# A change to a kernel

A Trainium2 kernel in raw Bass. Each change is traced through the code before it is run; then its result is given, and at the end why.

## The inputs

From the reference program:

~~~python
D_MODEL = 1024
BATCH = 1
SEQ = 256
DEPTH = 2
D_MIX = 2 * D_MODEL
SSD_WIDTH = D_MIX // 2
SSD_HEAD_DIM = 64
SSD_HEADS = SSD_WIDTH // SSD_HEAD_DIM
SSD_GROUPS = 2
SSD_STATE = 64
SSD_CONV = 4
SSD_CHUNK = 128
D_XBC = SSD_WIDTH + 2 * SSD_GROUPS * SSD_STATE
D_SSD_IN = SSD_WIDTH + D_XBC + SSD_HEADS
MLSTM_WIDTH = D_MIX // 4
MLSTM_HEAD_DIM = 128
MLSTM_HEADS = MLSTM_WIDTH // MLSTM_HEAD_DIM
MLSTM_CONV = 4
MLSTM_CHUNK = 128
D_MLSTM_IN = 2 * MLSTM_WIDTH + 2 * MLSTM_HEADS
RWKV_WIDTH = D_MIX // 4
RWKV_HEAD_DIM = 64
RWKV_HEADS = RWKV_WIDTH // RWKV_HEAD_DIM
RWKV_DECAY_RANK = 64
RWKV_AAA_RANK = 64
RWKV_GATE_RANK = 128
D_RWKV_IN = 3 * RWKV_WIDTH + RWKV_DECAY_RANK + RWKV_AAA_RANK + RWKV_GATE_RANK
D_IN = D_SSD_IN + D_MLSTM_IN + D_RWKV_IN
D_FF = 2816
FFN_HALF = 0.5
EPS = 1e-6
RWKV_GN_EPS = 64e-5
_first_inputs = first_inputs
_narrow_inputs = first_inputs
CTX_LEN = 256
GRID_W = 64
N_MIXERS = 2
FFN_DIM = 2816
N_FOURIER_GROUPS = 4
RET_HEADS = 4
N_MOD = 9
def setup_inputs(seed=0):
    out = dict(first_inputs(seed))
    for name, value in second_inputs(seed + 1).items():
        if name != "x":
            out[name + "_2"] = value
    return out
def setup_inputs(seed=0):
    import zlib
    import numpy as np
    out = dict(_drawn_inputs(seed))
    spreads = {}
    factors = {'ctx_2': 7.327,
     'c_ctx_2': 6.366,
     'ada_b_2': 8.0,
     'norm_g_2': 8.0,
     'final_g_2': 7.871,
     'four_b_2': 64.0,
     'ret_decay_2': 7.111}
    for name, (base, spread) in spreads.items():
        noise = np.random.default_rng([zlib.crc32(name.encode()), seed]).standard_normal(out[name].shape)
        drawn = base * np.exp(spread * noise) if base else spread * noise
        out[name] = jnp.asarray(drawn.astype(out[name].dtype))
    for name, factor in factors.items():
        out[name] = (out[name] * factor).astype(out[name].dtype)
    return out
~~~

## The kernel

This version passes the check below. Parts that the changes do not touch are left out, as marked.

~~~python
from contextlib import ExitStack
import numpy as np
import concourse.bass as bass
from concourse import mybir
F32 = mybir.dt.float32
F32R = mybir.dt.float32r
ALU = mybir.AluOpType
ACT = mybir.ActivationFunctionType
AX = mybir.AxisListType.X
P = 128
DECAY = float(np.exp(-0.5))
COLS1 = [("n1", 8), ("nm", 8), ("n2", 8), ("cw", 56), ("cb", 14), ("sn", 8), ("mn", 4), ("mu", 14),
         ("w0", 4), ("a0", 4), ("kk", 4), ("ka", 4), ("rk", 4), ("lw", 4), ("lb", 4)]
NCOL1 = sum(n for _, n in COLS1)
NCOLS = 2 * NCOL1 + 2 * 24 + 2 * 72 + 32
MASKS = ["ident", "tri", "ones", "negT", "neg", "bones", "l2", "l2t", "l4", "l8", "l16", "l32", "l64", "i2"]
RAW = 8
# ... lines 18 to 23 stand in the diff
        self.sem, self.n, self.at, self.counting = sem, 0, {}, True
class Part:
    def __init__(self, line, who):
        self.line, self.who = line, who
    def mark(self, *key):
        line = self.line
        line.n += 1
        if line.counting:
            line.at[(self.who, *key)] = line.at[(self.who, "end")] = line.n
        return line.sem, 1
    def __getitem__(self, key):
        key = (self.who, *key) if isinstance(key, tuple) else (self.who, key)
        return self.line.sem, self.line.at.get(key, 1) if self.line.counting else self.line.at[key]
    def ran(self):
        return (self.who, "end") in self.line.at
class Loads:
    def __init__(self, sem, count=1):
        self.sem, self.all = sem, (sem, 16 * count)
    def mark(self):
        return self.sem, 16
class Counting:
    def matmul(self, *a, **k):
        return self
    transpose = activation = tensor_tensor = tensor_scalar = scalar_tensor_tensor = tensor_copy = matmul
    tensor_reduce = reciprocal = memset = tensor_tensor_scan = dma_start = then_inc = matmul
class Engine:
    def __init__(self, eng, chained):
        self.eng, self.chained, self.seen, self.before = eng or Counting(), chained, {}, None
        self.counting = eng is None
    def wait_ge(self, sem, n):
        if n > self.seen.get(sem.name, 0):
            self.seen[sem.name] = n
            if not self.counting:
                self.eng.wait_ge(sem, n)
    def __call__(self):
        if self.chained and self.before:
            self.wait_ge(*self.before)
        return self.eng
    def mark(self, part, *key):
        inc = part.mark(*key)
        self.before = part.line.sem, part.line.n
        return inc
def mm(p, o, l, r, start=True, stop=True):
    return p().matmul(o, l, r, start=start, stop=stop, skip_group_check=True)
def mm3(p, o, wh, wl, xh, xl, start, stop):
    mm(p, o, wh, xh, start, False)
    mm(p, o, wh, xl, False, False)
    return mm(p, o, wl, xh, False, stop)
def bc(a, n):
    return a.unsqueeze(1).broadcast_to([a.shape[0], n, a.shape[1]])
def bl(a, n):
    return a.unsqueeze(2).broadcast_to([a.shape[0], a.shape[1], n])
def v256(b):
    return b[:, :].rearrange("p (a b) -> p a b", b=256)
def v128(b):
    return b[:, :].rearrange("p (a b) -> p a b", b=128)
def v64(b):
    return b[:, :].rearrange("p (a b) -> p a b", b=64)
def half(c):
    return slice((c % 2) * 256, (c % 2) * 256 + 256)
class Map:
    def __init__(self, nc, at, over=""):
        self.nc, self.at, self.name = nc, at, over
    def take(self, name, *shape, dt=F32):
        t = self.nc.alloc_sbuf_tensor_at(self.name + name, [P, *shape], dt, offset=self.at)
        self.at += (4 * int(np.prod(shape)) + 31) // 32 * 32
        assert self.at <= END
        return t[tuple(ALL for _ in range(len(shape) + 1))]
    def over(self, name):
        return Map(self.nc, self.at, self.name + name)
    def split(self, name, *shape):
        return self.take(name + "_h", *shape, dt=F32R), self.take(name + "_l", *shape, dt=F32R)
class Core:
    def __init__(self, nc, A, ctx):
        self.nc, self.A, self.ctx = nc, A, ctx
        self.lines, self.stages, self.order, self.opening = {}, {}, [], {}
        m = Map(nc, (nc.sbuf_base + LINE - 1) // LINE * LINE)
        at = [m.at + 8192 * i for i in range(5)] + [END - 8192 * (2 + i) for i in range(RAW - 5)]
        m.at = at[4] + 8192
        self.raw = [Map(nc, at[i]).take(f"raw{i}", 2048) for i in range(RAW)]
        self.far = at[3]
        self.lo = [Map(nc, at[i]).take(f"lo{i}", 2048, dt=F32R) for i in range(RAW)]
# ... lines 106 to 118 left out
        m.at = (m.at + LINE) // 256 * 256 + LINE
        self.free, self.end = m.at, END
        self.hi.append(Map(nc, m.at).take("hi2", 2048, dt=F32R))
# ... lines 122 to 132 left out
        self.xa = [self.xt[:, t, :] for t in range(2)]
# ... lines 134 to 142 left out
    def at(self, offset, name, *shape):
        return Map(self.nc, self.free + offset).take(name, *shape)
    def split(self, offset, name, *shape):
        return Map(self.nc, self.free + offset).split(name, *shape)
    def area(self, his=2):
        return Map(self.nc, self.free + (8192 if his == 3 else 0))
    def col(self, l, name, i=0, n=1):
        at = l * NCOL1
# ... lines 151 to 155 left out
    def plan(self):
# ... lines 157 to 159 left out
        for pos, name in enumerate(self.order):
# ... lines 161 to 180 left out
        for pos, name in enumerate(self.order):
            ends[name, self.phase[pos]] = pos
        first = 0
        for w, (s, n, r, width, pos) in enumerate(self.weights):
            if n == 0 and s.spare is not None:
                self.hi.append(s.spare)
                self.hislot.append((len(self.hi) - 1, None))
                self.early[next(i for i, n in enumerate(used) if n + 4 > w)].append(w)
# ... lines 189 to 200 left out
            if before is not None:
                t, _, _, _, free = self.weights[before]
                if self.phase[free] >= t.phases - t.tail:
                    free = ends[t.key, t.phases - 1]
                    if t is not s and free > first:
                        first = max(first, ends[s.key, 0])
                first = max(first, free)
                assert free < pos
                if free == first:
# ... lines 210 to 229 left out
        before = self.hislot[w][1]
# ... lines 231 to 240 left out
        for src, width, s, _, i, _, before in self.tiles:
# ... lines 242 to 252 left out
    def run(self, name, e, split=None):
        going = {}
        for pos, which in enumerate(self.order):
# ... lines 256 to 258 left out
            for w in self.early[pos] if split else ():
                split(e, w)
            next(going[which], None)
            for w in self.late[pos] if split else ():
                split(e, w)
class Stage:
    phases, his, places, since, tail, spare, his_first, near, hold = 1, 0, 0, (), 1, None, 0, 5, {}
    def __init__(self, K, kind, who, after=()):
        self.K, self.after, self.tiles, self.mine, self.last_of = K, after, {}, [], {}
# ... lines 268 to 283 left out
class Setup(Stage):
# ... lines 285 to 290 left out
        K, A = self.K, self.K.A
# ... lines 292 to 301 left out
        K, A = self.K, self.K.A
# ... lines 303 to 311 left out
    def vector(self, v):
        v().memset(self.K.st[:, 500:501], -0.5).then_inc(*v.mark(self.dv, "half"))
# ... lines 314 to 317 left out
    def gpsimd(self, g):
        g.wait_ge(*self.dv["half"])
# ... lines 320 to 334 left out
        K = self.K
# ... lines 336 to 350 left out
class Norm(Stage):
    idle = None
    def __init__(self, K, who, before, rows, hs, xs, o, scale, bias=None, mod=None, turn=None):
        super().__init__(K, "norm", who)
        self.before, self.rows, self.hs, self.scale, self.bias, self.mod = before, rows, hs, scale, bias, mod
        self.xs, self.o = xs, o
# ... lines 357 to 363 left out
        at = 2 * (j % 4) if len(self.rows) == 2 else 2 + 2 * (j % 3)
# ... lines 365 to 371 left out
    def tensor(self, p):
        K = self.K
# ... lines 374 to 379 left out
        p.wait_ge(*self.dv["xs", self.turn[-1]])
        for j, pair in enumerate(self.pairs):
            for m, (c, s) in enumerate(pair):
# ... lines 383 to 385 left out
                for t in range(2):
                    p.wait_ge(*(self.dv if c < 4 else self.ac)["xs", 2 * s + t])
                    x = p().transpose(b[:, t * 128:(t + 1) * 128], self.xs[:, 2 * s + t, c * 128:(c + 1) * 128], K.ident)
                x.then_inc(*p.mark(self.pe, "tr", j, m))
        yield
    def scalar(self, a):
        halves = [slice(0, 512), slice(512, 1024)]
        for i, t in enumerate(self.turn):
            for h, c in enumerate(halves):
                for s in self.before:
                    s.row(a, t, h)
                a().activation(self.xs[:, t, c], self.rows[t][:, c], ACT.Square, scale=1.0 / 32,
# ... lines 398 to 404 left out
        for j, pair in enumerate(self.pairs):
# ... lines 406 to 416 left out
            a().activation(self.hs[0][self.part(j)], self.out(j), ACT.Copy).then_inc(*a.mark(self.ac, "hi", j))
        yield
    def scaled_act(self, a, t):
        a.wait_ge(*self.po["r", t])
        a().activation(self.xs[:, t, 512:1024], self.rows[t][:, 512:1024], ACT.Copy,
                       scale=self.r[:, t:t + 1]).then_inc(*a.mark(self.ac, "xs", t))
    def scaled_dve(self, v, t):
        v.wait_ge(*self.po["r", t])
        v().tensor_scalar(self.xs[:, t, 0:512], self.rows[t][:, 0:512], self.r[:, t:t + 1], None,
                          ALU.mult).then_inc(*v.mark(self.dv, "xs", t))
    def vector(self, v):
        for i, t in enumerate(self.turn):
# ... lines 429 to 437 left out
        for j, pair in enumerate(self.pairs):
# ... lines 439 to 451 left out
        K, at = self.K, 8 * (3 * j + 1)
# ... lines 453 to 455 left out
    def low(self, v, j):
        v.wait_ge(*self.ac["hi", j])
        v().tensor_tensor(self.hs[1][self.part(j)], self.out(j), self.hs[0][self.part(j)].bitcast(F32),
# ... lines 459 to 474 left out
        K = self.K
# ... lines 476 to 490 left out
        K = self.K
# ... lines 492 to 511 left out
class Gated:
    def __init__(self, gates, rows, rot):
        self.gates, self.rows, self.rot = gates, rows, rot
    def vector(self, v, s, k, t, h, bank):
        c = slice(h * 512, (h + 1) * 512)
        o = self.rot[:, h, :]
        self.gates.done(v)
        v().tensor_tensor(o, bank[:, :], self.gates.gb[:, t // 2, c], ALU.mult).then_inc(*v.mark(s.dv, "out", k, t, h))
# ... lines 520 to 523 left out
class Half:
    gates = None
# ... lines 526 to 536 left out
class Ffn(Stage):
    def __init__(self, K, who, norm, finish, gu, down, parts, nt, rot, hf):
        super().__init__(K, "ffn", who)
        self.norm, self.finish, self.parts, self.nt = norm, finish, parts, nt
        self.his, self.places = (3, 8) if nt == 2 else (2, 7)
        self.rot, self.hf, self.tail, self.loads = rot, hf, nt, ()
        ph, j, n = 0, 0, 0
        self.groups, self.hold = [], {}
        for k, count in enumerate(parts):
# ... lines 546 to 565 left out
        at = 4 * (k % 2) + 2 * (j % 2)
# ... lines 567 to 573 left out
    def tensor(self, p):
        K, nt, N, hs, hf = self.K, self.nt, 128 * self.nt, self.norm.hs, self.hf
        self.enter(p)
        n, J = 0, 0
        for k, count in enumerate(self.parts):
            for j in range(count):
# ... lines 580 to 586 left out
                for h, o in enumerate(self.pair(k, J)):
                    for c in range(8):
                        if J == 0:
                            self.norm.ready(p, c)
                        x = mm3(p, o, wh[:, c, h, :], wl[:, c, h, :], hs[0][:, c, 0:N], hs[1][:, c, 0:N], c == 0, c == 7)
# ... lines 592 to 596 left out
            if k == 0 and self.finish.gates:
                p.wait_ge(*self.finish.gates.rows.ac["row"])
            for group in self.groups[k]:
# ... lines 600 to 605 left out
                for at, ((i, chunk), t) in enumerate(order):
# ... lines 607 to 612 left out
                    for h in range(2):
                        c = slice(h * 512, (h + 1) * 512)
                        x = mm3(p, self.back(k, t, h)[:, :], hf[0][:, j, rows], hf[1][:, j, rows], wh[:, c], wl[:, c],
# ... lines 616 to 627 left out
    def scalar(self, a):
        N = 128 * self.nt
# ... lines 630 to 633 left out
        for k, count in enumerate(self.parts):
            for j in range(count):
                s = self.rot[:, J % 3, :]
# ... lines 637 to 644 left out
                a().activation(self.hf[0][:, j, 0:N], s, ACT.Copy).then_inc(*a.mark(self.ac, "hi", J))
# ... lines 646 to 654 left out
    def vector(self, v):
        N = 128 * self.nt
        self.enter(v)
        J = 0
        for k, count in enumerate(self.parts):
            for j in range(count):
                s = self.rot[:, J % 3, :]
# ... lines 662 to 665 left out
                v().tensor_tensor(self.hf[1][:, j, 0:N], s, self.hf[0][:, j, 0:N].bitcast(F32),
# ... lines 667 to 678 left out
class RowNorm(Stage):
    phases = 2
    def __init__(self, K, who, before, gain, junk, src, result=None, ctx=None):
        super().__init__(K, "rows", who)
        self.before, self.gain, self.junk, self.src, self.result, self.ctx = before, gain, junk, src, result, ctx
# ... lines 684 to 692 left out
    def scalar(self, a):
        K = self.K
        for t in range(2):
            for h in range(2):
# ... lines 697 to 699 left out
                a().activation(self.junk[:, t, c], K.xa[t][:, c], ACT.Square, scale=1.0 / 32,
# ... lines 701 to 708 left out
    def vector(self, v):
        K = self.K
        v.wait_ge(*self.loaded.all)
        for t in range(2):
# ... lines 713 to 717 left out
            for h in range(2):
                c = slice(512 * h, 512 * h + 512)
                v().scalar_tensor_tensor(out=K.xa[t][:, c], in0=K.xa[t][:, c], scalar=r, in1=self.gain[:, c], op0=ALU.mult,
                                         op1=ALU.mult).then_inc(*v.mark(self.dv, "x", t, h))
            yield
    def store(self, sp):
        o = self.result.rearrange("o (t p) d -> t p (o d)", p=P)
        for t in range(2):
            for h in range(2):
                c = slice(512 * h, 512 * h + 512)
                sp.wait_ge(*self.dv["x", t, h])
                sp().dma_start(o[t][:, c], self.K.xa[t][:, c]).then_inc(*self.stored.mark())
        sp.wait_ge(*self.stored.all)
class Mixer:
    def __init__(self, K, l):
# ... lines 733 to 737 left out
        assert m.at == K.free + 10240
        self.hx = m.split(who + "hx", 8, 256)
        self.gl = m.take(who + "gl", 256)
        assert m.at == K.free + ROWS
        far = Map(K.nc, K.far)
# ... lines 743 to 746 left out
        self.ys = out.split("ys", 16, 256)
# ... lines 748 to 766 left out
        self.Xt = Map(K.nc, first).take(who + "Xt", 2, 1024)
        self.zt = Map(K.nc, first + 8192).take(who + "zt", 2, 1024)
        self.sw = Map(K.nc, first + 16384).take(who + "sw", 3, 4, 128)
        self.ot = Map(K.nc, first + 24576).take(who + "ot", 2, 512)
        rest = Map(K.nc, first + 28672).over(who + "rest")
# ... lines 772 to 780 left out
        xt, zt = (Map(K.nc, first + i).split(who + f"ys{i}", 4, 256) for i in (0, 8192))
# ... lines 782 to 797 left out
        self.l, self.M, self.norm = l, M, norm
# ... lines 799 to 810 left out
        A, l, small = self.K.A, self.l, self.M.small
# ... lines 812 to 816 left out
        K = self.K
# ... lines 818 to 829 left out
        K, us = self.K, self.M.us
# ... lines 831 to 841 left out
class Prep(Stage):
# ... lines 843 to 852 left out
    def tensor(self, p):
        K, M, ps = self.K, self.M, self.K.ps
        t1, A, D = M.t[1], self.ac, self.dv
# ... lines 856 to 858 left out
        for j, name in enumerate(("w", "a")):
            rows = slice(64 * j, 64 * j + 64)
            for c in range(4):
                mm(p, ps[2 * j + c // 2][:, half(c)], M.small[rows, c * 128:(c + 1) * 128],
# ... lines 863 to 872 left out
        for c in range(4):
            mm(p, ps[c // 2][:, half(c)], M.spread[0:8, c, :], M.t[2][0:8, 0, :]).then_inc(*p.mark(self.pe, "rn", c))
# ... lines 875 to 877 left out
        for c in range(4):
            mm(p, ps[2 + c // 2][:, half(c)], K.bones, M.t[3][:, c, :]).then_inc(*p.mark(self.pe, "rk", c))
        yield
        p.wait_ge(*D["kkn", 1])
        for q, name in enumerate(("v", "KR0", "abe", "k")):
# ... lines 883 to 905 left out
    def scalar(self, a):
        K, M, l, ps = self.K, self.M, self.l, self.K.ps
# ... lines 908 to 914 left out
        for c in range(4):
            a.wait_ge(*self.pe["w", c | 1])
            a().activation(M.sgw[:, c, :], ps[c // 2][:, half(c)], ACT.Sigmoid,
                           bias=K.col(l, "w0", c)).then_inc(*a.mark(self.ac, "w", c))
        yield
        for c in range(4):
            a.wait_ge(*self.pe["a", c | 1])
            a().activation(M.ab[:, c, :], ps[2 + c // 2][:, half(c)], ACT.Sigmoid,
# ... lines 923 to 943 left out
        K, M, l, ps = self.K, self.M, self.l, self.K.ps
# ... lines 945 to 1002 left out
class Inv(Stage):
# ... lines 1004 to 1007 left out
    def tensor(self, p):
        K, M, ps = self.K, self.M, self.K.ps
        E, D, A, G = self.pe, self.dv, self.ac, self.po
        self.enter(p)
        for T in range(2):
# ... lines 1013 to 1073 left out
            for i in range(2):
# ... lines 1075 to 1079 left out
                for h in range(8):
                    c, j = divmod(h, 2)
                    hs, os = slice(h * 64, (h + 1) * 64), slice(64 * j, 64 * j + 64)
                    mm(p, b[os, c * 128:c * 128 + 64], M.nT[rs, T * 8 + h, 0:64], M.bet[rs, T, hs])
                    mm(p, b[os, c * 128 + 64:c * 128 + 128], M.cht[rs, T, hs], M.vt[rs, T, hs], True, False)
                    x = mm(p, b[os, c * 128 + 64:c * 128 + 128], M.bet[rs, T, hs], M.nT[rs, T * 8 + h, 64:128],
# ... lines 1086 to 1089 left out
        K, M, ps = self.K, self.M, self.K.ps
# ... lines 1091 to 1114 left out
        K, M, ps, D = self.K, self.M, self.K.ps, self.dv
# ... lines 1116 to 1164 left out
        K, M, G = self.K, self.M, self.po
# ... lines 1166 to 1189 left out
class Scan(Stage):
# ... lines 1191 to 1196 left out
        K, M, ps, E, D = self.K, self.M, self.K.ps, self.pe, self.dv
# ... lines 1198 to 1248 left out
    def scalar(self, a):
        M, l = self.M, self.l
        self.enter(a)
        for i, nm in enumerate(("mlstm_wq", "mlstm_wk", "mlstm_wv")):
# ... lines 1253 to 1281 left out
        K, M, l, ps, E, D = self.K, self.M, self.l, self.K.ps, self.pe, self.dv
# ... lines 1283 to 1330 left out
        self.M, self.norm, self.prep = M, norm, prep
# ... lines 1332 to 1339 left out
        K, M, E, hx = self.K, self.M, self.pe, self.M.hx
# ... lines 1341 to 1383 left out
class RestOut(Stage):
    phases = 25
    def __init__(self, K, l, M, rest, inv):
        super().__init__(K, "rout", f"rout{l}")
# ... lines 1388 to 1390 left out
        K, M, E = self.K, self.M, self.rest.pe
# ... lines 1392 to 1426 left out
    def columns(self, c):
        return self.rest.bank(c // 2)[:, half(c)] if c < 10 else self.M.xm[:, c - 10, :]
    def vector(self, v):
        K, M, D = self.K, self.M, self.dv
# ... lines 1431 to 1452 left out
        v().tensor_scalar(M.nA, M.nA, -1.0, None, ALU.mult).then_inc(*v.mark(D, "A"))
# ... lines 1454 to 1457 left out
class Turned(Stage):
# ... lines 1459 to 1466 left out
    def turn_act(self, a, first, count, banks, name):
        for c in range(count):
            a.wait_ge(*self.pe["back", c // 2])
            a().activation(self.M.yc[first + c][0], self.K.ps[banks[c // 2]][:, half(c)], ACT.Copy,
                           scale=self.K.col(self.l, name, c)).then_inc(*a.mark(self.ac, "hi", c))
    def turn_dve(self, v, first, count, banks, name):
        for c in range(count):
            hi, lo = self.M.yc[first + c]
            v.wait_ge(*self.ac["hi", c | 1])
            v().scalar_tensor_tensor(out=lo, in0=self.K.ps[banks[c // 2]][:, half(c)], scalar=self.K.col(self.l, name, c),
                                     in1=hi.bitcast(F32), op0=ALU.mult, op1=ALU.subtract).then_inc(*v.mark(self.dv, "lo", c))
class Ssd(Turned):
# ... lines 1479 to 1488 left out
        K, M, ps, E, D, A = self.K, self.M, self.K.ps, self.pe, self.dv, self.ac
# ... lines 1490 to 1569 left out
    def scalar(self, a):
        K, M, ps, E, D, A = self.K, self.M, self.K.ps, self.pe, self.dv, self.ac
        self.enter(a)
        for n in range(4):
# ... lines 1574 to 1576 left out
            if n == 1:
                a.wait_ge(*D["en"])
                a().activation(self.wd, self.en, ACT.Exp).then_inc(*a.mark(A, "wd"))
                a().activation(self.xa1, self.acu[:, 16:32], ACT.Exp).then_inc(*a.mark(A, "xa"))
# ... lines 1581 to 1610 left out
        K, M, ps, E, D, A = self.K, self.M, self.K.ps, self.pe, self.dv, self.ac
# ... lines 1612 to 1659 left out
        K, M, T, g, q = self.K, self.M, n // 4, n // 2 % 2, n % 2
# ... lines 1661 to 1669 left out
    def add_across(self, v, g):
        M = self.M
        tmp, x = M.xw[:, g * 512:(g + 1) * 512], M.Xt[:, 1, g * 512:(g + 1) * 512]
        v.wait_ge(*self.ac["xa"])
# ... lines 1674 to 1679 left out
        K, M = self.K, self.M
# ... lines 1681 to 1697 left out
class Mlstm(Turned):
# ... lines 1699 to 1713 left out
    def tensor(self, p):
        K, M, ps, E, D, A = self.K, self.M, self.K.ps, self.pe, self.dv, self.ac
        xcc, xm, qT, kT, vt, Dm = M.xc[:, 10:14, :], M.xm, self.qT, self.kT, self.vt, self.Dm
        four = [slice(h * 128, (h + 1) * 128) for h in range(4)]
# ... lines 1718 to 1723 left out
        for T in range(2):
            for h in range(4):
                at = 4 * T + h
                mm(p, ps[4 + T][:, four[h]], M.nl[:, at:at + 1].broadcast_to([P, 128]), K.tri, True, False)
                x = mm(p, ps[4 + T][:, four[h]], M.li[:, at:at + 1].broadcast_to([P, 128]), K.ident, False, True)
# ... lines 1729 to 1740 left out
        for h in range(4):
            x = mm(p, ps[6][:, four[h]], xcc[:, h, 0:128], M.sw[:, 1, h, :])
        x.then_inc(*p.mark(E, "kt"))
        yield
        for T in range(2):
            p.wait_ge(*A["qk", 1 + T])
            for h in range(4):
                x = mm(p, ps[4 if T else 7][:, four[h]], xm[:, h, tok[T]], M.sw[:, 2, h, :])
# ... lines 1749 to 1756 left out
        for h in range(4):
            x = mm(p, ps[6][:, four[h]], M.kt[:, h, :], M.vw[:, h, :])
# ... lines 1759 to 1766 left out
        for T in range(2):
            p.wait_ge(*D["s", T])
            for h in range(4):
                x = p().transpose(ps[4 if T else 5][:, four[h]], Dm[T][:, h, :], K.ident)
# ... lines 1771 to 1776 left out
        for h in range(4):
            mm(p, ps[6][:, four[h]], qT[:, h, tok[1]], self.Cs[:, h, :])
# ... lines 1779 to 1801 left out
        K, M, ps, E, D, A = self.K, self.M, self.K.ps, self.pe, self.dv, self.ac
# ... lines 1803 to 1866 left out
        K, M, ps, E, D, A = self.K, self.M, self.K.ps, self.pe, self.dv, self.ac
# ... lines 1868 to 1948 left out
class MixOut(Stage):
# ... lines 1950 to 1965 left out
    def tensor(self, p):
        K = self.K
        yield
        p.wait_ge(*self.ssd.dv["lo", 7])
        for q in range(7):
            parts = [(q + i, c) for i in range(2 if q == 6 else 1) for c in range(2)]
            order = [(a, t) for t in range(2) for a in parts] if q == 6 else [(a, t) for a in parts for t in range(2)]
            for at, ((n, c), t) in enumerate(order):
# ... lines 1974 to 2011 left out
class Out(Stage):
# ... lines 2013 to 2021 left out
    def tensor(self, p):
        K, ys = self.K, self.ys
        self.enter(p)
        yield
        for q in range(7):
            parts = [(q + i, c) for i in range(2 if q == 6 else 1) for c in range(2)]
            order = [(a, t) for t in range(2) for a in parts] if q == 6 else [(a, t) for a in parts for t in range(2)]
            for at, ((n, chunk), t) in enumerate(order):
# ... lines 2030 to 2076 left out
class Fourier(Stage):
    his, phases, places, tail = 2, 15, 7, 4
    def __init__(self, K, who, before, l, rows, finish):
        super().__init__(K, "four", who)
        self.before, self.l, self.rows, self.finish = before, l, rows, finish
        self.Z, self.fs = K.at(0, "fZ", 2, 4, 257), K.split(16384, "fs", 8, 512)
        self.wx, self.d2, self.mid = K.at(67584, "fwx", 1024), K.at(63488, "fd2", 2, 512), K.at(71680, "fmid", 256)
        self.wxs = [Map(K.nc, K.free + at).take(f"fwx{at}", 1024, dt=F32R) for at in (12288, 67584)]
        self.hT, self.rot, self.d1 = K.at(72704, "fhT", 8, 256), K.at(80896, "frot", 2, 512), K.at(84992, "fd1", 2, 257)
        self.sines, self.fx = K.at(87104, "fsin", 2, 256), K.split(98304, "fx", 512)
        self.xs = [K.at(0, "fxs0", 2, 1024), K.at(90112, "fxs", 2, 1024)]
        self.ms, self.r = K.st[:, 0:4].rearrange("p (t h) -> p t h", h=2), K.st[:, 8:10]
        self.first, self.second = Loads(K.sem("four_first")), Loads(K.sem("four_second"), 2)
        for q, t in enumerate(back_tiles(K.A["four_w_2"], 0, 8)):
# ... lines 2091 to 2100 left out
    def tensor(self, p):
        K, E = self.K, self.pe
        yield
        for s in range(2):
            for i in range(21):
# ... lines 2106 to 2111 left out
                if i < 8:
                    for t in range(2):
                        p.wait_ge(*(self.dv if i < 4 else self.ac)["xs", s, t])
                        x = p().transpose(b[:, t * 128:(t + 1) * 128], self.xs[s][:, t, i * 128:(i + 1) * 128], K.ident)
# ... lines 2116 to 2121 left out
                else:
                    g = i - 16
                    p.wait_ge(*self.second.all)
                    for h in range(2 if g < 4 else 1):
                        for m in range(2):
                            if g < 4:
                                self.emptied(p, 21 * s + 8 + 4 * m + g)
                                z, o = self.Z[:, m, g, h * 128:(h + 1) * 128], b[:, half(h)]
                            else:
                                z, o = self.Z[:, m, :, 256], b[0:4, 0:256]
                            x = mm(p, o, z, self.d2[:, m, half(h)], m == 0, m == 1)
# ... lines 2133 to 2137 left out
        for q in range(4):
            wh, wl = (w.rearrange("p (c n) -> p c n", n=1024) for w in self.ready(p, q))
            order = [(jj, t) for jj in range(2) for t in range(4)] if q < 3 else [(jj, t) for t in range(4) for jj in range(2)]
            for at, (jj, t) in enumerate(order):
# ... lines 2142 to 2159 left out
    def scalar(self, a):
        K, E, A, l = self.K, self.pe, self.ac, self.l
# ... lines 2162 to 2165 left out
        for s in range(2):
            for i in range(21):
# ... lines 2168 to 2180 left out
                elif i >= 16:
# ... lines 2182 to 2188 left out
                    if g:
                        a.wait_ge(*self.dv["e", n - 1])
                        a().activation(self.fs[0][:, 2 * g - 2:2 * g, half(s)], self.rot[:, (g - 1) % 2, :].rearrange(
                            "p (a b) -> p a b", a=2), ACT.Copy).then_inc(*a.mark(A, "hi", s, g - 1))
                    if g == 4:
                        a.wait_ge(*self.dv["e", n])
                        a().activation(self.fx[0][0:5, half(s)], self.mid[0:5, :], ACT.Copy).then_inc(*a.mark(A, "hi", s, 4))
# ... lines 2196 to 2207 left out
    def squares(self, a, s):
        for t in range(2):
            for h in range(2):
                c = slice(512 * h, 512 * h + 512)
                self.before.row(a, 2 * s + t, h)
                a().activation(self.xs[s][:, t, c], self.rows[2 * s + t][:, c], ACT.Square, scale=1.0 / 32,
                               accum_out=self.ms[:, t, h:h + 1]).then_inc(*a.mark(self.ac, "sq", s, t, h))
    def norm_act(self, a, s):
        for t in range(2):
            a.wait_ge(*self.po["r", s, t])
            a().activation(self.xs[s][:, t, 512:1024], self.rows[2 * s + t][:, 512:1024], ACT.Copy,
                           scale=self.r[:, t:t + 1]).then_inc(*a.mark(self.ac, "xs", s, t))
    def vector(self, v):
        K, E, D, l = self.K, self.pe, self.dv, self.l
# ... lines 2222 to 2226 left out
        for s in range(2):
            for i in range(21):
                n = 21 * s + i
                if self.mine_dve(n):
# ... lines 2231 to 2237 left out
                    elif i < 20:
                        g = i - 16
                        u, sines, o = self.bank(n)[:, 0:256], self.sines[:, g % 2, :], self.rot[:, g % 2, :]
# ... lines 2241 to 2245 left out
                    else:
# ... lines 2247 to 2251 left out
                        fx = (slice(0, 5), half(s))
# ... lines 2253 to 2271 left out
    def low(self, v, s, g):
        fs = (ALL, slice(2 * g, 2 * g + 2), half(s))
        v.wait_ge(*self.ac["hi", s, g])
        v().tensor_tensor(self.fs[1][fs], self.rot[:, g % 2, :].rearrange("p (a b) -> p a b", a=2),
                          self.fs[0][fs].bitcast(F32), ALU.subtract).then_inc(*v.mark(self.dv, "lo", s, g))
    def norm_dve(self, v, s):
# ... lines 2278 to 2281 left out
        for t in range(2):
            v.wait_ge(*self.po["r", s, t])
            v().tensor_scalar(self.xs[s][:, t, 0:512], self.rows[2 * s + t][:, 0:512], self.r[:, t:t + 1], None,
                              ALU.mult).then_inc(*v.mark(self.dv, "xs", s, t))
# ... lines 2286 to 2297 left out
class Ret(Stage):
# ... lines 2299 to 2301 left out
        self.norm, self.yT = norm, yT
# ... lines 2303 to 2316 left out
    def project(self, p, h, kh):
        K, hs = self.K, self.norm.hs
        wh, wl = (w.rearrange("p (k n) -> p k n", k=4) for w in self.ready(p, 6 * h + kh))
        for m in range(2):
            for k in range(4):
# ... lines 2322 to 2324 left out
                mm3(p, K.ps[0][:, m * 256:(m + 1) * 256], wh[:, k, n0:n0 + 128], wl[:, k, n0:n0 + 128],
                    hs[0][:, kk, 0:256], hs[1][:, kk, 0:256], kk == 0 and m == 0, kk == 7)
        for m in range(2):
            if h == 0:
                self.norm.ready(p, 7 if m or kh else 3)
            for k in range(4):
                n0, kk = 256 + m * 128, 4 * kh + k
                x = mm3(p, K.ps[1 + m][:, :], wh[:, k, n0:n0 + 128], wl[:, k, n0:n0 + 128], hs[0][:, kk, :],
                        hs[1][:, kk, :], kk == 0, kk == 7)
        x.then_inc(*p.mark(self.pe, "tile", 6 * h + kh))
    def halves(self, p, h, kh, first, banks):
        K, hs, D, A, n = self.K, self.norm.hs, self.dv, self.ac, 6 * h + first + kh
        wh, wl = (w.rearrange("p (k n) -> p k n", k=4) for w in self.ready(p, n))
        for t, b in enumerate(banks):
# ... lines 2339 to 2345 left out
            for k in range(4):
                kk = 4 * kh + k
                x = mm3(p, K.ps[b][:, :], hs[0][:, kk, c], hs[1][:, kk, c], wh[:, k, :], wl[:, k, :], kk == 0, kk == 7)
        x.then_inc(*p.mark(self.pe, "tile", n))
    def tensor(self, p):
        K, ps, E, D, A = self.K, self.K.ps, self.pe, self.dv, self.ac
# ... lines 2352 to 2354 left out
        for h in range(4):
# ... lines 2356 to 2360 left out
            for tj in range(4):
                keys, c = self.qr[:, 1] if tj < 2 else self.qk[:, 2], slice(tj % 2 * 128, tj % 2 * 128 + 128)
                for m in range(2):
                    x = mm(p, ps[tj // 2][:, half(tj)], keys[:, m, c], self.qr[:, 0, m, :], m == 0, m == 1)
# ... lines 2365 to 2394 left out
        K, ps, E, D, A, C = self.K, self.K.ps, self.pe, self.dv, self.ac, self.K.A
# ... lines 2396 to 2436 left out
        K, ps, E, D, A = self.K, self.K.ps, self.pe, self.dv, self.ac
# ... lines 2438 to 2458 left out
            yield
            for q in range(2):
                v.wait_ge(*E["w", h, q])
                v().tensor_tensor(self.w[:, 2 * q:2 * q + 2], v256(ps[q]), self.M[:, 2 * q:2 * q + 2],
                                  ALU.mult).then_inc(*v.mark(D, "w", h, q))
            yield
            for t in range(2):
                v.wait_ge(*E["y", h, t])
                v().tensor_copy(y[:, t, :], ps[5 + t][:, :]).then_inc(*v.mark(D, "y", h, t))
            v().tensor_reduce(self.mu, y, AX, ALU.add).then_inc(*v.mark(D, "sum", h))
            v().tensor_scalar(self.mu, self.mu, 1.0 / 512, None, ALU.mult).then_inc(*v.mark(D, "mu", h))
            for t in range(2):
                v().tensor_scalar(y[:, t, :], y[:, t, :], self.mu[:, t:t + 1], None,
                                  ALU.subtract).then_inc(*v.mark(D, "yc", h, t))
            yield
            v.wait_ge(*self.po["r", h])
            for t in range(2):
                v.wait_ge(*A["g", h, t])
                v().scalar_tensor_tensor(out=y[:, t, :], in0=y[:, t, :], scalar=self.va[:, t:t + 1], in1=self.g[:, t, :],
                                         op0=ALU.mult, op1=ALU.mult).then_inc(*v.mark(D, "yn", h, t))
            yield
            yield
    def gpsimd(self, g):
        va = self.va
        self.enter(g)
        yield
        yield
        for h in range(4):
            for _ in range(4):
                yield
            g.wait_ge(*self.ac["sq", h, 1])
            g().tensor_scalar(va, va, 1.0 / 512, 1e-6, ALU.mult, ALU.add).then_inc(*g.mark(self.po, "ms", h))
            g().tensor_tensor(va, va, self.K.st[:, 500:501].broadcast_to([P, 2]), ALU.pow).then_inc(*g.mark(self.po, "r", h))
            yield
            yield
def network(K):
    A, order, stages = K.A, K.order, K.stages
    filled, rows_of = [0], []
    def put(name, stage):
        stages[name], stage.key = stage, name
        return stage
    def run(s):
        order.append(s.key)
    def fill(n=1):
        for _ in range(n):
            if filled[0] < Ada.phases:
                filled[0] += 1
                run(K.ada)
    def fill_to(tiles):
        while filled[0] < min(4 * tiles, Ada.phases):
            fill()
    def ffn(s, gates=(), late=0):
        gates = list(gates)
        for k, count in enumerate(s.parts):
            for j in range(count):
                run(s)
                if s.nt == 4:
                    fill(4)
                elif filled[0] or j > 3:
                    fill()
                if gates and j >= late:
                    run(gates.pop(0))
            for g in s.groups[k]:
                if len(g) == 1:
                    for _ in range(s.nt if g == s.groups[k][-1] else 1):
                        run(s)
                    if s.nt == 2:
                        fill(2)
    def join(s, *norms):
        norm = norms[-1]
        for t in range(s.tail):
            run(s)
            if len(norms) > 1:
                if t:
                    run(norm)
                run(norms[0])
            elif s.tail < 4 or t:
                run(norm)
        if s.tail == 4 or len(norms) > 1:
            run(norm)
# ... lines 2539 to 2549 stand in the diff
            for _ in range(3):
                run(norm)
            run(setup)
        else:
            join(before, norm)
        if (l, which) != (1, 2):
            ffn(s)
        return s
    def mixers(l, before):
        M = Mixer(K, l)
        norm = put(f"mn{l}", Norm(K, f"mn{l}", [before], K.xa, M.hx, K.at(ROWS, f"mn{l}xs", 2, 1024),
                                  K.at(ROWS + 8192, f"mn{l}no", 3, 512), lambda c, s: K.col(l, "nm", c)))
        norm.idle = 0, 14
        prw = put(f"prw{l}", ProjRw(K, l, M, norm))
        prep = put(f"prep{l}", Prep(K, l, M, prw))
        inv = put(f"inv{l}", Inv(K, l, M, prep))
        scan = put(f"scan{l}", Scan(K, l, M, inv))
        rest = put(f"rest{l}", Rest(K, l, M, norm, prep))
        ev = put(f"rout{l}", RestOut(K, l, M, rest, inv))
        ssd = put(f"ssd{l}", Ssd(K, l, M, scan, ev))
        ml = put(f"ml{l}", Mlstm(K, l, M, scan, ev, ssd))
        out = put(f"out{l}", MixOut(K, f"out{l}", M, rest, scan, ssd, ml, A["w_out"][l], Whole(K.xa)))
        def beside(s, *counts):
            for n in counts:
                run(s)
                for i in range(n):
                    run(rest)
        def conv(n=1):
            for _ in range(n):
                run(ev)
        join(before, norm)
        for _ in range(prw.phases):
            run(prw)
        for i in range(4):
            run(rest)
        beside(prep, 0, 4, 6, 6, 2, 4, 2, 0)
        beside(inv, 1, 1)
        conv()
        beside(inv, 1, 1)
        conv()
        beside(inv, 1, 2)
        conv()
        beside(inv, 1, 2)
        conv()
        beside(inv, 1, 1)
        conv()
        beside(inv, 1, 1)
        conv()
        beside(inv, 1, 2)
        conv()
        beside(inv, 2, 1)
        conv()
        beside(inv, 1, 1)
        for i in range(2):
            beside(inv, 1)
            conv()
            beside(inv, 1)
        beside(inv, 1, 1, 1)
        conv()
        beside(inv, 2, 2)
        conv()
        beside(inv, 3)
        beside(scan, 4)
        conv()
        beside(scan, 4)
        conv(2)
        beside(scan, 6)
        conv(7)
        beside(scan, 3, 3, 4, 4)
        conv()
        for i in range(10):
            run(rest)
        beside(scan, 10)
        conv(2)
        for s in "osmsmsmsmsmsmsmsmsmsmsmsmsmsmsmsmomomomomoo":
            run({"s": ssd, "m": ml, "o": out}[s])
        return out, [ssd, ml]
# ... lines 2627 to 2633 stand in the diff
                                    lambda c, v: K.mods[:, l, 24 * j + c, v:v + 1], (l, j), turn))
        if j == 0:
            rows_of.append(put(f"grow{l}", GateRows(K, l, norm, 6)))
        gates = put(name + "g", Gates(K, name + "g", [norm], rows_of[l], j, nt // 2, gb))
        s = put(name, Ffn(K, name, norm, Gated(gates, rows, K.at(fin, name + "fin", 2, 512)), A["ffn_gu_2"][l, j // 2],
                          A["ffn_w_down_2"][l, j // 2], parts, nt, K.at(rot, name + "rot", 3, N), hf))
        if spare:
            s.spare = Map(K.nc, K.free + spare).take(name + "hi", 2048, dt=F32R)
        return norm, [rows_of[l]] * (0 if j else 2) + [gates], s
    setup = put("set", Setup(K))
    K.setup, K.ada = setup, put("ada", Ada(K, setup))
    run(setup)
    K.opening = {0: 3, 1: 4}
    ct = Map(K.nc, K.end - 8192).take("ct", 2, 1024)
    both = K.xa + [ct[:, t, :] for t in range(2)]
    s = setup
# ... lines 2650 to 2660 stand in the diff
    join(s, rows1, norm)
    ffn(half, gates)
    gb, rot = K.at(49152, "four_gb", 2, 1024), K.at(59392, "four_fin", 2, 512)
    gates = put("fourgates", Gates(K, "fourg", [half], rows_of[0], 1, 2, gb))
    four = put("four", Fourier(K, "four", half, 0, both, Gated(gates, both, rot)))
    for s in (half, half, four, half, half, four, gates, four, four, four, four, four, four):
# ... lines 2667 to 2673 stand in the diff
    ffn(half, gates)
    fill_to(72)
    before = half
    norm, gates, half = half_ffn(1, 0, 4, [11, 11], both, before, 45056, 61440, (0, 16384), 90112, 32768, 38912,
                                 (45056, 67584), 69632)
    norm.idle = 0, 22
    join(before, norm)
    ffn(half, gates)
    yT, hs = K.at(8192, "retyT", 16, 256), K.split(24576, "reths", 8, 512)
    m = Map(K.nc, K.free + 57344)
    norm = put("retn", Norm(K, "retn", [half], both, hs, K.at(8192, "retxs", 4, 1024), K.at(57344, "retno", 3, 512),
                            lambda c, v: K.sct[:, c, v:v + 1], lambda c, v: K.mods[:, 1, 24 + c, v:v + 1], (1, 1)))
    ret = put("ret", Ret(K, "ret", norm, yT, ct, m))
    ret.spare = K.area().take("rethi", 2048, dt=F32R)
    assert m.at <= K.end - 2 * 8192, (m.at, K.end - 2 * 8192)
    ys = K.split(24576, "ys", 16, 256)
    gb, rot = K.at(57344, "retgb", 1, 1024), K.at(63488, "retfin", 2, 512)
    gates = put("retgates", Gates(K, "retg", [ret], rows_of[1], 1, 1, gb))
    rout = put("retout", Out(K, "retout", [ret], A["ret_w_out_2"][0], yT, ys, Gated(gates, K.xa, rot), 6))
    norm.idle = 0, 22
    join(half, norm)
    for _ in range(ret.phases):
        run(ret)
    for q in range(rout.phases - rout.tail):
# ... lines 2698 to 2704 stand in the diff
    join(rout, norm)
    ffn(half, gates)
    K.final = put("rows2", RowNorm(K, "rows2", [half], K.at(83968, "fg", 1024), K.at(53248, "junk2", 2, 1024), A["final_g_2"],
                                   K.out))
    half.loads = [K.final]
    for _ in range(half.tail):
        run(half)
        run(K.final)
def build(nc, A, out):
    with ExitStack() as ctx:
        K = Core(nc, A, ctx)
        K.out = out
        network(K)
        K.plan()
        for name in ("pe", "ac", "dv", "po"):
            program(K, name, None)
        K.start_over()
        block = ctx.enter_context(nc.Block())
        @block.sync
        def _(eng):
            sp = Engine(eng, False)
            K.setup.sync(sp)
            K.fetch(sp)
            K.final.store(sp)
        @block.tensor
        def _(eng):
            program(K, "pe", eng)
        @block.scalar
        def _(eng):
            program(K, "ac", eng)
        @block.vector
        def _(eng):
            program(K, "dv", eng)
        @block.gpsimd
        def _(eng):
            program(K, "po", eng)
def program(K, name, eng):
    e = Engine(eng, name != "pe")
    K.run(name, e, {"ac": K.split_hi, "dv": K.split_lo}.get(name))
def constants():
    f = np.float32
    i = np.arange(128)
    a, b = np.meshgrid(i, i, indexing="ij")
    ch = a // 64 == b // 64
    def level(n):
        h = n // 2
        return ((a // n == b // n) & (a % n < h) & (b % n >= h)).astype(f)
    m = dict(ident=np.eye(128), tri=a <= b, ones=np.ones((128, 128)), negT=np.where(a <= b, 0, -1e30),
             neg=np.where(b <= a, 0, -1e30), bones=ch, l2=level(2).T, l2t=level(2), l4=level(4), l8=level(8),
             l16=level(16), l32=level(32), l64=level(64), i2=np.hstack([np.eye(128)[:, :64] + np.eye(128)[:, 64:]] * 2))
    c = {"c_msk": np.stack([np.asarray(m[n], f) for n in MASKS], 1)}
    strict, incl = (ch & (a < b)).astype(f), (ch & (a <= b)).astype(f)
    c["c_mask2"] = np.stack([strict, incl], 1)
    c["c_scan"] = np.broadcast_to((np.arange(256) % 64 != 0).astype(f), (128, 256)).copy()
    n = np.arange(256)
    ang = 2 * np.pi * ((n[:, None] * n[None, :]) % 256) / 256
    C, S = np.cos(ang), np.sin(ang)
    d1 = np.concatenate([C[:, :128], S[:, :128], C[:, 128:129]], 1).astype(f)
    d2 = (np.concatenate([C, S], 1) / 256).astype(f)
    c["c_dft1"] = d1.reshape(2, 128, 257).transpose(1, 0, 2).copy()
    c["c_dft2"] = d2.reshape(2, 128, 512).transpose(1, 0, 2).copy()
    inv = (f(10000.0) ** (-np.arange(64, dtype=f) / f(64))).astype(f)
    row, colm = (n // 64).astype(f), (n % 64).astype(f)
    g = np.concatenate([row[:, None] * inv, colm[:, None] * inv], 1).astype(f)
    c["c_rope"] = np.stack([np.cos(g).T, np.sin(g).T], 1).astype(f)
    dif = n[None, :] - n[:, None]
    t = np.stack([np.concatenate([np.maximum(dif, 0), 256 + dif]), np.concatenate([np.maximum(-dif, 0), 256 - dif])])
    c["c_far"] = t.astype(f).reshape(2, 4, 128, 256).transpose(2, 0, 1, 3).copy()
    t = np.stack([dif >= 0, dif <= 0]).astype(f)
    c["c_which"] = t.reshape(2, 2, 128, 256).transpose(2, 0, 1, 3).copy()
    return c
def layout(x):
    col = lambda a: np.ascontiguousarray(a).reshape(-1, 128).T
    d = {}
    def tiles(w, n):
        m = w.shape[1] // n
        return np.ascontiguousarray(w.reshape(8, 128, m, n).transpose(2, 1, 0, 3)).reshape(m, 128, 8 * n)
    def gate_up(g, u):
        w = np.stack([g.reshape(8, 128, 22, 128), u.reshape(8, 128, 22, 128)])
        return np.ascontiguousarray(w.transpose(3, 2, 1, 0, 4)).reshape(22, 128, 2048)
# ... lines 2785 to 2809 left out
    for n in ("x", "mlstm_wq", "mlstm_wk", "mlstm_wv", "rwkv_w_up", "rwkv_a_up", "rwkv_g_up", "w_out", "ctx_2",
              "final_norm", "final_g_2", "ret_w_out_2"):
# ... lines 2812 to 2840 left out
    arrays, A = {}, {}
# ... lines 2842 to 2844 left out
        A[name] = nc.dram_tensor("in_" + name, a.shape, mybir.dt.from_np(a.dtype), kind="ExternalInput").ap()
# ... lines 2846 to 2849 left out
~~~

## The check

Each version is built for the chip and then run in the instruction-level simulator with its race detector on. The run must end, and the outputs must be finite and agree with the reference within bounds. A version can fail by a data race, a semaphore race, a deadlock, NaN or inf, wrong values, a read of memory that it has not written, or a refusal by the build. The simulator fills memory that was never written with NaN and refuses most reads of bytes that still belong to an earlier tile.

## Change 1, to the kernel above

~~~diff
--- before.py
+++ after.py
@@ -18,6 +18,7 @@
 ROWS = 27648
 END = 229248
 LINE = 128
+BEGINS = {"f10": 32, "f20": 96, "f11": 160, "f21": 224, "half12": 192, "half00": 32, "half02": 224, "half10": 0}
 ALL = slice(None)
 class Line:
     def __init__(self, sem):
@@ -2539,11 +2540,11 @@
         run(norm)
     def first(l, which, before, since=()):
         name, gain = f"f{which}{l}", "n1" if which == 1 else "n2"
-        norm = put(name + "n", Norm(K, name + "n", [before], K.xa, K.split(8192, name + "hs", 8, 256),
-                                    K.at(ROWS, name + "xs", 2, 1024), K.at(ROWS + 8192, name + "no", 3, 512),
+        norm = put(name + "n", Norm(K, name + "n", [before], K.xa, K.split(8192 + BEGINS[name], name + "hs", 8, 256),
+                                    K.at(ROWS + 256, name + "xs", 2, 1024), K.at(ROWS + 8192 + 256, name + "no", 3, 512),
                                     lambda c, s: K.col(l, gain, c)))
         s = put(name, Ffn(K, name, norm, Half(K.xa), A[f"ffn{which}_w_gate_up"][l], A[f"ffn{which}_w_down"][l], [22], 2,
-                          K.at(8192 + 16384, name + "rot", 3, 256), K.split(ROWS + 16384, name + "hf", 22, 256)))
+                          K.at(8192 + 16384 + 256, name + "rot", 3, 256), K.split(ROWS + 16384, name + "hf", 22, 256)))
         s.since = since
         norm.idle = None if before is setup else (0, 15) if which == 1 else (4, 15)
         if before is setup:
@@ -2627,7 +2628,7 @@
     def half_ffn(l, j, nt, parts, rows, before, xs, o, hs, gb, rot, fin, hf, spare, turn=None):
         name, N = f"half{l}{j}", 128 * nt
         gb = K.at(gb, name + "gb", nt // 2, 1024)
-        hs = [Map(K.nc, K.free + at).take(f"{name}hs{i}", 8, N, dt=F32R) for i, at in enumerate(hs)]
+        hs = [Map(K.nc, K.free + at + BEGINS[name]).take(f"{name}hs{i}", 8, N, dt=F32R) for i, at in enumerate(hs)]
         hf = [Map(K.nc, K.free + at).take(f"{name}hf{i}", max(parts), N, dt=F32R) for i, at in enumerate(hf)]
         norm = put(name + "n", Norm(K, name + "n", [before], rows[:nt], hs, K.at(xs, name + "xs", nt, 1024),
                                     K.at(o, name + "no", 3, 512), lambda c, v: K.sct[:, c, v:v + 1],
@@ -2650,11 +2651,11 @@
     for l in range(2):
         s = first(l, 1, s)
         s = first(l, 2, *mixers(l, s))
-    rows1 = put("rows1", RowNorm(K, "rows1", [s], K.at(89088, "fn", 1024), K.at(ROWS, "junk1", 2, 1024), A["final_norm"],
+    rows1 = put("rows1", RowNorm(K, "rows1", [s], K.at(89344, "fn", 1024), K.at(ROWS, "junk1", 2, 1024), A["final_norm"],
                                  None, ct))
     s.loads = [rows1]
-    norm, gates, half = half_ffn(0, 0, 4, [11, 11], both, rows1, ROWS, ROWS + 16384, (0, 72704), 16384, 93184, 89088,
-                                 (ROWS, 50176), 16384, [2, 3, 0, 1])
+    norm, gates, half = half_ffn(0, 0, 4, [11, 11], both, rows1, ROWS, ROWS + 16384, (0, 72704), 16640, 93440, 89344,
+                                 (ROWS, 50176), 16640, [2, 3, 0, 1])
     norm.idle = 0, 30
     ffn(s, [norm, norm], late=8)
     fill_to(36)
@@ -2667,7 +2668,7 @@
         run(s)
     for _ in range(3):
         run(four)
-    norm, gates, half = half_ffn(0, 2, 4, [11, 11], both, four, 0, 16384, (45056, 61440), 90112, 77824, 83968, (0, 22528),
+    norm, gates, half = half_ffn(0, 2, 4, [11, 11], both, four, 0, 16384, (45056, 61440), 90112, 78080, 84224, (0, 22528),
                                  90112)
     norm.idle = 0, 17
     join(four, norm)
@@ -2698,7 +2699,8 @@
         run(rout)
         if q < 1:
             run(gates)
-    norm, gates, half = half_ffn(1, 2, 2, [22], K.xa, rout, 8192, 16384, (53248, 61440), 69632, 79872, 75776, (8192, 30720),
+    norm, gates, half = half_ffn(1, 2, 2, [22], K.xa, rout, 8192, 16384, (53248, 61440), 69632 + 256,
+                                 79872, 75776, (8192, 30720),
                                  None)
     half.since = [ret]
     norm.idle = 0, 21
~~~

### Trace

1. The hunks, in order.
   - (a) A new `BEGINS` dict gives byte offsets for eight names.
   - (b) `first`: `hs` moves up by `BEGINS[name]`; `xs`, `no` and `rot` move up by 256; `hf` stays.
   - (c) `half_ffn`: both `hs` maps move up by `BEGINS[name]`.
   - (d) `fn` 89088→89344. `half00`: gb and spare 16384→16640, rot 93184→93440, fin 89088→89344.
   - (e) `half02`: rot 77824→78080, fin 83968→84224.
   - (f) `half12`: gb 69632→69888.
   - No semaphore, PSUM bank, shape or loop changes. All moves are in SBUF.

2. Names. `first` builds `f"f{which}{l}"`: f10, f20, f11, f21. `half_ffn` is called with (0,0), (0,2), (1,0), (1,2): half00, half02, half10, half12. All eight are keys of `BEGINS`, which is defined at module level, so no KeyError. Every offset is a multiple of 32, so 4-byte operands remain element-aligned, as the Trainium skill's SBUF page requires of an operand's start.

3. `first`, bytes relative to `K.free`. Each half of `hs` is 8*256*4 = 8192. With the largest offset, 224 (f21): hi 8416..16608, lo 16608..24800. `rot` is 3*256*4 = 3072: 24832..27904. `xs` is 8192: 27904..36096. `no` is 6144: 36096..42240. `hf` is 22*1024 = 22528 per half: 44032..66560 and 66560..89088. No two meet; the tightest gap is 32 bytes. `hi2` at 0..8192 lies below. Closed inside the stage.

4. Does f21's `rot`, now ending at 27904, meet later buffers that still start at ROWS = 27648? `junk1` (27648..35840) and half00's `xs` (27648..44032) both overlap its third slot, 26880..27904. half00's turn is `[2, 3, 0, 1]`, and rows 2 and 3 sit at 35840..44032, outside `rot`; these are the ones that `ffn(s, [norm, norm], late=8)` runs beside f21. `junk1` and rows 0, 1 come after f21's rows. A finished row needs the down matmuls, which read `hf[0]` and `hf[1]`, whose writers are the last readers of `rot` (`a().activation(self.hf[0][:, j, 0:N], s, ...)` and the vector subtraction). That chain orders them.

5. f21's `xs` and `no` against half00's early rows, 35840..44032: `no` and the end of `xs` lie there. Both belong to f21's norm, consumed before its gate-up matmuls finish; the old ranges overlapped the same buffers. The waits inside the norm's gaps are left out, but the pairs are old pairs. f20 to f11 uses equal `xs` places and `rot` stops where `xs` begins, at 27904.

6. Mixers. `hx` is 10240..26624 and `gl` ends at 27648. f10's `rot` and `hs` still lie over most of that range, and `rot` now runs on to 27904. f20's `xs` row 0 is 27904..32000, 256 bytes higher than before, while `out` may still read its second row's inputs. The address behind `first` in `Mixer` is left out, so whether a live `ys` piece starts at 31744 cannot be read. The printed lines show no conflict.

7. half00, offset 32. `hs`: 32..16416 and 72736..89120. gb is 2*4096: 16640..24832; the gap to 16416 holds. `spare` is 8192, same 16640..24832, aliasing gb exactly as before. `hf`: 27648..50176, 50176..72704. `fin` 4096: 89344..93440. `rot` 6144: 93440..99584. `fn` 89344..93440 clears f21's `hf` end and `hs[1]`'s end, 89120. Fourier already reaches 98304+4096 = 102400 with seven places, as half00 has, so 99584 adds no new extent.
   For `fn`, f21 has eight places and the eighth slot begins at END-32768 = 196480. Seven places bound Fourier by 204672, hence free ≤ 102272 if that fit is honoured, and 102272+93440 = 195712 is below 196480.

8. half00 beside `four`, whose phases interleave with its tail. Rows 2 and 3 read `gb[1]`, now 20736..24832. `fs[0]` has 2048 bytes per chunk from 16384: chunk 4 begins at 24576, a new overlap of 256 bytes. Is it ordered? ScalarE writes `fs[0]` in rising g: chunks 2 and 3 (20480..24576, g=1) come before chunk 4 (g=2). Chunks 2 and 3 overlapped `gb[1]` in the old layout, so whatever orders them precedes the later write on the same queue, whose waits persist. The same holds for `gb[0]`, 16640..20736, running into chunk 2. `wxs[0]` at 12288..16384 stays below gb.

9. `four.xs[1]` at 90112..98304 against `fin` (halves 89344..91392, 91392..93440): the first square covers 90112..92160 and meets both halves; with 89088..91136 and 91136..93184 it met both too. `rot` slots meet the same parts, and `fx` still meets only the third slot. `fsin` 87104..89152 met the old `fin` by 64 bytes and no longer does; `hs[1]` overlaps it by 32 bytes more, but is read out before the tail.

10. half02, offset 224: `hs` 45280..61664 and 61664..78048; `rot` 78080..84224; `fin` 84224..88320; gb and spare 90112..98304; `hf` 0..45056. No contact. The Fourier buffers beneath (`fhT` to 80896, `frot` to 84992, `fd1`, `fsin`) were beneath the old ranges as well. half10 keeps offset 0; its spare 69632..77824 lies in half02's dead `hs`, below `rot`.

11. half12, offset 192: `hs` 53440..61632, 61632..69824; gb one row of 4096: 69888..73984, below `fin` 75776..79872; `rot` 79872..82944; `hf` 8192..53248. `fg` at 83968 is clear. `junk2` 53248..61440 is written in the tail, when `hs` has been consumed. From `rout`, `ys` (to 57344), `retgb` (to 61440) and `retfin` (63488..67584) lie under `hs`, whose writes follow the finished rows. Ret's buffers there are far earlier.

12. Weighing: all bytes inside each stage close, and cross-stage overlaps stay between ordered pairs. The riskiest new access is `fs[0]` chunk 4 over `gb[1]`, closed by ScalarE's earlier write of chunks 2 and 3. The unseen mixer addresses leave some doubt. The forecast is a pass.

Verdict before the run: it passes the check (chance of passing: 80 in 100).

### Result

The version passed the check. It also gave the right result on a Trainium2 chip.

## Why change 1 passed

A near version read memory that it had not written, or went out of bounds:

~~~text
RuntimeError: Attempt to read data for sbuf tensor fx_h_263 (id: 220) accessed memory that's potentially conflicting with
  - half02hi_276 (line 89, 
~~~

From that version to this one:

~~~diff
--- before.py
+++ after.py
@@ -2669,6 +2669,6 @@
     for _ in range(3):
         run(four)
-    norm, gates, half = half_ffn(0, 2, 4, [11, 11], both, four, 0, 16384, (45056, 61440), 90368, 78080, 84224, (0, 22528),
-                                 90368)
+    norm, gates, half = half_ffn(0, 2, 4, [11, 11], both, four, 0, 16384, (45056, 61440), 90112, 78080, 84224, (0, 22528),
+                                 90112)
     norm.idle = 0, 17
     join(four, norm)
~~~

The deciding place is the top of `half02`'s spare. `s.spare = Map(K.nc, K.free + spare).take(name + "hi", 2048, dt=F32R)` takes 8192 bytes, and the call passes 90112 for both `gb` and `spare`. `half02hi` therefore covers 90112..98304 from `K.free`, ending exactly where `K.split(98304, "fx", 512)` puts `fx_h` (98304..100352).

The near version passed 90368, giving 90368..98560: 256 bytes inside `fx_h`. Its message names that pair, a read of `fx_h` conflicting with `half02hi`. The only differing lines are those two numbers. The likely writer is the early weight split into the spare while `four` still needs `fx`; the message does not print it. The rule, from the message and the check's description, is that most reads are refused where their bytes belong to another tensor at that moment.

Leaving 90112 alone is possible because the shifted neighbours still fit below it: `hs` ends at 78048, `rot` is 78080..84224 and `fin` is 84224..88320. The spare still lies over `fxs` (90112..98304), which is `xs[1]` and whose last printed use is the transposes that open the second pass of `four`.

The passing version ran correctly in the simulator and on a chip; no chip run of the near version is shown.

The trace in hindsight. Step 10 came nearest: it computed "gb and spare 90112..98304" but never compared that end with `fx` at 98304, the edge that the near version crossed. Step 12 called `fs[0]` chunk 4 over `gb[1]` the riskiest access; the near version's failure was at another boundary.

Step 3 is false in "the tightest gap is 32 bytes": `rot` ends at 27904 where `xs` starts, and `xs` ends at 36096 where `no` starts, so gaps are 0. They still do not overlap.

Step 5 is false in "the pairs are old pairs" for f21's `xs`: it used to end at 35840, where half00's row 2 begins, so its overlap with the early rows at 35840..36096 is new. Only the pair with `no` is old.

Steps 5, 6 and 8 rested on left-out waits or addresses, and step 7 assumed the seven-place fit. The result settles these doubts for this version only.

To carry over. When buffers at fixed offsets are shifted, add each one's size and compare its new end with every tensor of the still-running neighbouring stage, including a spare weight buffer that is filled early.
